# A change to a kernel

A Trainium2 kernel in Tile. Each change is traced through the code before it is run; then its result is given, and at the end why.

## The inputs

From the reference program:

~~~python
D_MODEL = 1024
BATCH = 1
SEQ = 1024
DEPTH = 2
N_A_LAYERS = DEPTH // 2
N_B_LAYERS = DEPTH - N_A_LAYERS
CHUNK = 128
A_WIDTH = 2 * D_MODEL
A_GROUPS = 8
A_GROUP_CH = A_WIDTH // A_GROUPS
HEAD_DIM = 64
N_Q_HEADS = D_MODEL // HEAD_DIM
N_KV_HEADS = 4
Q_PER_KV = N_Q_HEADS // N_KV_HEADS
B_WIDTH = N_Q_HEADS * HEAD_DIM
KV_WIDTH = N_KV_HEADS * HEAD_DIM
WINDOW = 128
BLOCK = 128
EPS = 1e-6
kernel_name = "yoco_gmlp_swa_sink_hybrid"
_drawn_inputs = setup_inputs
def setup_inputs(seed: int = 0) -> dict:
    key = jax.random.key(seed)
    ks = jax.random.split(key, 20)
    f32 = jnp.float32
    nrm = lambda k, shape, scale: jax.random.normal(k, shape, f32) * scale
    x = jax.random.normal(ks[0], (BATCH, SEQ, D_MODEL), f32)
    a_w_in = nrm(ks[1], (N_A_LAYERS, D_MODEL, 3 * A_WIDTH), D_MODEL ** -0.5)
    a_ln_g = 1.0 + nrm(ks[2], (N_A_LAYERS, A_WIDTH), 0.05)
    a_ln_b = nrm(ks[3], (N_A_LAYERS, A_WIDTH), 0.02)
    a_w_s = nrm(ks[4], (N_A_LAYERS, A_GROUPS, CHUNK, CHUNK), CHUNK ** -0.5)
    a_b_s = 1.0 + nrm(ks[5], (N_A_LAYERS, A_GROUPS, CHUNK), 0.1)
    a_w_out = nrm(ks[6], (N_A_LAYERS, A_WIDTH, D_MODEL), A_WIDTH ** -0.5)
    a_pre_g = 1.0 + nrm(ks[7], (N_A_LAYERS, D_MODEL), 0.05)
    a_post_g = 1.0 + nrm(ks[8], (N_A_LAYERS, D_MODEL), 0.05)
    kv_norm_g = 1.0 + nrm(ks[9], (D_MODEL,), 0.05)
    w_k = nrm(ks[10], (D_MODEL, KV_WIDTH), D_MODEL ** -0.5)
    w_v = nrm(ks[11], (D_MODEL, KV_WIDTH), D_MODEL ** -0.5)
    b_w_in = nrm(ks[12], (N_B_LAYERS, D_MODEL, 2 * B_WIDTH), D_MODEL ** -0.5)
    b_sinks = nrm(ks[13], (N_B_LAYERS, N_Q_HEADS), 0.5)
    b_w_out = nrm(ks[14], (N_B_LAYERS, B_WIDTH, D_MODEL), B_WIDTH ** -0.5)
    b_pre_g = 1.0 + nrm(ks[15], (N_B_LAYERS, D_MODEL), 0.05)
    b_post_g = 1.0 + nrm(ks[16], (N_B_LAYERS, D_MODEL), 0.05)
    return {"x": x, "a_w_in": a_w_in, "a_ln_g": a_ln_g, "a_ln_b": a_ln_b, "a_w_s": a_w_s,
            "a_b_s": a_b_s, "a_w_out": a_w_out, "a_pre_g": a_pre_g, "a_post_g": a_post_g,
            "kv_norm_g": kv_norm_g, "w_k": w_k, "w_v": w_v, "b_w_in": b_w_in, "b_sinks": b_sinks,
            "b_w_out": b_w_out, "b_pre_g": b_pre_g, "b_post_g": b_post_g}
def setup_inputs(seed=0):
    import zlib
    import numpy as np
    out = dict(_drawn_inputs(seed))
    spreads = {}
    factors = {'a_ln_b': 5.672}
    for name, (base, spread) in spreads.items():
        noise = np.random.default_rng([zlib.crc32(name.encode()), seed]).standard_normal(out[name].shape)
        drawn = base * np.exp(spread * noise) if base else spread * noise
        out[name] = __import__('jax').numpy.asarray(drawn.astype(out[name].dtype))
    for name, factor in factors.items():
        out[name] = (out[name] * factor).astype(out[name].dtype)
    return out
~~~

## The kernel

This version passes the check below. Parts that the changes do not touch are left out, as marked.

~~~python
from contextlib import ExitStack
import concourse.bass as bass
import concourse.tile as tile
from concourse import mybir
from concourse._compat import with_exitstack
F32 = mybir.dt.float32
F32R = mybir.dt.float32r
BF16 = mybir.dt.bfloat16
U32 = mybir.dt.uint32
AF = mybir.ActivationFunctionType
ALU = mybir.AluOpType
P = 128
D = 1024
S = 1024
TH = 512
NH = S // TH
KT = D // P
AW = 2048
CT = AW // P
G = 8
NB = S // P
EPS = 1e-6
G_PRE, G_LNG, G_LNB, G_KV, G_BPRE = 0, 8, 24, 40, 48
N_GAIN = 56
C_ID, C_BIAS, C_MERGE, C_PREV, C_QS = 0, 128, 640, 768, 896
N_CONST = 898
def step(*gens):
    for g in gens:
        next(g, None)
def chain(*gens):
    for g in gens:
        yield from g
def drain(g):
    for _ in g:
        pass
# ... lines 36 to 55 left out
):
    nc = tc.nc
    PS = bass.MemoryType.PSUM
    big = ctx.enter_context(tc.tile_pool(name="big", bufs=1))
    const = ctx.enter_context(tc.tile_pool(name="const", bufs=1))
    wpool = ctx.enter_context(tc.tile_pool(name="wpool", bufs=2))
    st = ctx.enter_context(tc.tile_pool(name="st", bufs=2))
    psum = ctx.enter_context(tc.tile_pool(name="psum", bufs=4, space=PS))
    dram = ctx.enter_context(tc.tile_pool(name="dram", bufs=1, space=bass.MemoryType.DRAM))
    def bank(tag, name):
        return psum.tile([P, 512], F32, tag=tag, name=name)
    h1d = [[dram.tile([P, D], F32, name=f"h1d{h}_{t}") for t in range(4)] for h in range(NH)]
    gn = const.tile([P, N_GAIN], F32, name="gn")
    nc.scalar.dma_start(out=gn, in_=gains)
    ident = const.tile([P, P], F32, name="ident")
    ones = const.tile([P, P], F32, name="ones")
    nc.vector.memset(ones, 1.0)
    small = const.tile([P, 5], F32, name="small")
# ... lines 74 to 76 left out
    def raw_tile(name):
        return wpool.tile([P, 1024], F32, tag="raw", name=f"raw_{name}", bufs=3)
    def wload(src, name):
        raw = raw_tile(name)
        nc.sync.dma_start(out=raw, in_=src)
        return raw
    def split(hi, lo, src):
        nc.scalar.activation(hi, src, AF.Copy)
        nc.vector.tensor_tensor(lo, src, hi.bitcast(F32), ALU.subtract)
    def split_scaled(hi, lo, src, g):
        nc.scalar.activation(hi, src, AF.Copy, scale=g)
        nc.vector.scalar_tensor_tensor(lo, src, g, hi.bitcast(F32), ALU.mult, ALU.subtract)
    class Weights:
        def __init__(self):
            self.order = []
            q, z = ([(wqz[i, m], "q") for m in range(8)] for i in range(2))
            kv = [(wkv[kp], f"kv{kp}") for kp in range(4)]
            self.order += q + kv + z + kv + q + z
            self.order += [(wo_b[gd, cp], "") for gd in range(2) for cp in range(4)]
            self.raw, self.done, self.at = [], [], 0
        def load(self, i):
            while len(self.raw) <= min(i, len(self.order) - 1):
                n = len(self.raw)
                src, kind = self.order[n]
                self.raw.append(wload(src, f"w{n}"))
        def split(self, i):
            while len(self.done) <= min(i, len(self.order) - 1):
                n = len(self.done)
                self.load(n)
                raw, kind = self.raw[n], self.order[n][1]
                hi = wpool.tile([P, 1024], F32R, tag="whi", name=f"whi{n}")
                lo = wpool.tile([P, 1024], F32R, tag="wlo", name=f"wlo{n}")
                halves = [slice(kk * 512, kk * 512 + 512) for kk in range(2)]
                if kind == "q":
                    rv = raw.rearrange("p (k c) -> p k c", k=KT)
                    g = gn[:, G_BPRE:G_BPRE + KT].unsqueeze(2).broadcast_to([P, KT, P])
                    nc.gpsimd.tensor_tensor(rv, rv, g, ALU.mult)
                if kind[:2] == "kv":
                    for kk, cs in enumerate(halves):
                        split_scaled(hi[:, cs], lo[:, cs], raw[:, cs], gain(G_KV, 2 * int(kind[2:]) + kk))
                else:
                    split(hi, lo, raw)
                self.done.append((hi, lo))
        def get(self):
            self.split(self.at)
            self.at += 1
            return self.done[self.at - 1]
        def ahead(self):
            self.split(self.at)
            self.load(self.at + 1)
    def gain(c, k):
        return gn[:, c + k:c + k + 1]
    weights = Weights()
    def wnext():
        w = weights.get()
        weights.ahead()
        return w
    def mm3(out, a_hi, a_lo, b_hi, b_lo, start, stop):
        nc.tensor.matmul(out, lhsT=a_hi, rhs=b_hi, start=start, stop=False, skip_group_check=True)
        nc.tensor.matmul(out, lhsT=a_hi, rhs=b_lo, start=False, stop=False, skip_group_check=True)
        nc.tensor.matmul(out, lhsT=a_lo, rhs=b_hi, start=False, stop=stop, skip_group_check=True)
    def pair(tag, name):
        return (big.tile([P, KT, TH], F32R, tag=tag + "a", name=name + "_hi"),
                big.tile([P, KT, TH], F32R, tag=tag + "b", name=name + "_lo"))
    def rstd(dst, ss, name, n=4):
        nc.vector.tensor_scalar(dst, ss, 1.0 / D, EPS, ALU.mult, ALU.add)
        nc.gpsimd.tensor_tensor(dst, dst, nhalf[:, :n], ALU.pow)
    def sumsq(acc, src, name):
        j = st.tile([P, src.shape[-1]], BF16, tag="junk", name=f"junk_{name}", bufs=1)
        nc.scalar.activation(j, src, AF.Square, accum_out=acc)
    def load_tok(src, name):
        t = st.tile([P, D], F32, tag="xt", name=name)
        nc.sync.dma_start(out=t, in_=src)
        return t
    def xrow(h, t):
        return x[h * TH + t * P:h * TH + (t + 1) * P, :]
    HT = KT // 2
    def add(out, a, b, op, eng=None):
        (eng or nc.vector).tensor_tensor(out, a, b, op)
    def copy(out, a):
        nc.scalar.activation(out, a, AF.Copy)
    def xrow(h, t):
        return x[h * TH + t * P:h * TH + (t + 1) * P, :]
    class Ring:
        def __init__(self, *places):
            self.places, self.at = places, 0
        def take(self, name):
            self.at += 1
            return self.places[(self.at - 1) % len(self.places)](name)
    def raw_of(pool, tag, bufs):
        return lambda name: pool.tile([P, 1024], F32, tag=tag, name=f"{tag}_{name}", bufs=bufs)
    def pair_of(pool, t, bufs):
        return lambda name: [pool.tile([P, 1024], F32R, tag=t + e, name=f"{t}{e}_{name}", bufs=bufs)
                             for e in ("hi", "lo")]
    def split_piece(ring, src, name):
        hi, lo = (t[:, 0:src.shape[-1]] for t in ring.take(name))
        split(hi, lo, src)
        return hi, lo
    def load(t, src):
        nc.sync.dma_start(out=t, in_=src)
        return t
    def sum_tile(name):
        return st.tile([P, 1024], F32, tag="xt", name=name)
    SLOT = {1: "P2a", 2: "P2b", 6: "P0a", 5: "P0b", 7: "P3a", 4: "P3b"}
    T = {}
    def t_alloc(m):
        if m in SLOT:
            t = big.tile([P, 2, HT, TH], F32R, tag=SLOT[m], name=f"T{m}")
            T[m] = (t[:, 0], t[:, 1])
        else:
            T[m] = tuple(big.tile([P, HT, TH], F32R, tag=f"P1_{i}", name=f"T{m}_{i}") for i in range(2))
    rx = [const.tile([P, 4], F32, name=f"rx{h}") for h in range(NH)]
    r1 = [const.tile([P, 4], F32, name=f"r1_{h}") for h in range(NH)]
    mv = const.tile([P, NB, 2], F32, name="mv")
    ve = const.tile([P, NB], F32, name="ve")
    vd = dram.tile([NB, P, AW], F32, name="vd")
    td = {m: dram.tile([8, P, TH], F32, name=f"td{m}") for m in range(1, 8)}
    def x_stats(h, raws):
        ss = const.tile([P, 4], F32, name=f"ssx{h}")
        for t in range(4):
            xs = load(raws.take(f"xs{h}_{t}"), xrow(h, t))
            sumsq(ss[:, t:t + 1], xs, f"x{h}_{t}")
            if t < 3:
                yield
        rstd(rx[h], ss, f"x{h}")
        yield
    bc = const.tile([P, NH, TH], F32, tag="gpost", name="bc")
    def broadcast_rstd():
        for h in range(NH):
            dg = sum_tile(f"dg{h}")[:, 0:512].rearrange("p (a b) -> p a b", a=4)
            for j in range(4):
                nc.vector.tensor_scalar(dg[:, j], ident, rx[h][:, j:j + 1], None, ALU.mult)
            ps = bank("s", f"bc{h}")
            nc.tensor.matmul(ps, lhsT=ones, rhs=dg.rearrange("p a b -> p (a b)"), start=True, stop=True)
            copy(bc[:, h], ps)
    uv_ctx = ExitStack()
    uv = uv_ctx.enter_context(tc.tile_pool(name="uv", bufs=1, reuse_waits="tile"))
    def shared(i, shape, dtype, name):
        return uv.tile(shape, dtype, tag=f"shared{i}", name=name)
    def v_layer(ahead):
        vp_ctx = ExitStack()
        vp = vp_ctx.enter_context(tc.tile_pool(name="vp", bufs=1, reuse_waits="tile"))
# ... lines 219 to 221 left out
        xa = big.tile([P, 2, HT, TH], F32, tag="P3b", name="xa")
        xb = big.tile([P, HT, TH], F32, tag="P1_1", name="xb")
        tch = big.tile([P, HT, TH], F32, tag="P1_0", name="tch")
        sch = None
        def xload(dst, l, j, k0, n):
            src = xT[(l * HT + k0) * P:(l * HT + k0 + n) * P, j * TH:(j + 1) * TH]
            nc.sync.dma_start(out=dst[:, k0:k0 + n], in_=src.rearrange("(k p) t -> p k t", p=P))
        def g(l, k):
            return gain(G_PRE, l * HT + k)
        def x22(u, name):
            r = raws.take(name).rearrange("p (k t) -> p k t", k=2)
            src = xT[(HT + 2 * u) * P:(HT + 2 * u + 2) * P, TH:2 * TH]
            nc.sync.dma_start(out=r, in_=src.rearrange("(k p) t -> p k t", p=P))
            return r
        def t_split(m, u, src):
            ks = slice(2 * u, 2 * u + 2)
            split(T[m][0][:, ks], T[m][1][:, ks], src)
        def t_prep(m, u):
            if u == 0:
                t_alloc(m)
            ks = (2 * u, 2 * u + 1)
            if m in (1, 2):
                l = m - 1
                src = xa[:, 0] if m == 1 else xb
                for k in ks:
                    split_scaled(T[m][0][:, k], T[m][1][:, k], src[:, k], g(l, k))
            elif m == 5:
                for k in ks:
                    nc.scalar.activation(xa[:, 0, k], xa[:, 0, k], AF.Copy, scale=g(0, k))
                    nc.vector.scalar_tensor_tensor(tch[:, k], xa[:, 1, k], g(0, k), xa[:, 0, k],
                                                   ALU.mult, ALU.subtract)
                t_split(m, u, tch[:, ks[0]:ks[0] + 2])
            elif m == 6:
                r = x22(u, f"x22a{u}")
                for i, k in enumerate(ks):
                    nc.vector.scalar_tensor_tensor(tch[:, k], r[:, i], g(1, k), tch[:, k], ALU.mult, ALU.subtract)
                t_split(m, u, tch[:, ks[0]:ks[0] + 2])
            elif m == 7:
                t = xa[:, 0, ks[0]:ks[0] + 2]
                add(t, tch[:, ks[0]:ks[0] + 2], t, ALU.subtract)
                t_split(m, u, t)
            elif m == 4:
                for k in ks:
                    nc.vector.scalar_tensor_tensor(tch[:, k], xb[:, k], g(1, k), tch[:, k], ALU.mult, ALU.subtract)
                t_split(m, u, tch[:, ks[0]:ks[0] + 2])
            else:
                r = x22(u, f"x22c{u}")
                for i, k in enumerate(ks):
                    split_scaled(T[m][0][:, k], T[m][1][:, k], r[:, i], g(1, k))
        def s_prep(Q, m, u):
            def raw(i, n):
                return load(raws.take(f"{Q}{m}{u}_{i}{n}"), wv_in[2 * Q + i, n])
            name = f"{Q}{m}{u}"
            if m in (1, 2, 4):
                return split_piece(pieces, raw(m // 4, u + 2 * (m > 1)), name)
            s = sch[:, 2 * u:2 * u + 2].rearrange("p a b -> p (a b)")
            if m == 5:
                add(s, raw(1, u), raw(1, 2 + u), ALU.add)
            elif m == 6:
                add(s, s, raw(0, u), ALU.subtract)
            elif m == 7:
                s3 = raw(1, 2 + u)
                add(s3, s3, s, ALU.subtract)
                s = s3
            else:
                add(s, raw(0, 2 + u), s, ALU.subtract)
            return split_piece(pieces, s, name)
        stats = vp.tile([P, NB, 4, 6], F32, name="bst")
        def emit(slot_, i, j, t, Q):
            qd = 2 * Q + i
            nc.vector.bn_stats(stats[:, 4 * j + t, qd], slot_)
            nc.scalar.dma_start(out=vd[4 * j + t, :, qd * 512:(qd + 1) * 512], in_=slot_)
        def done(out, src, i, j, t, Q):
            nc.scalar.activation(out, src, AF.Gelu_apprx_tanh, scale=rx[j][:, t:t + 1])
            emit(out, i, j, t, Q)
        ORDER = (1, 2, 5, 6, 7, 4, 3)
        steps = [(Q, m, u) for Q in range(2) for m in ORDER for u in range(2)]
        ready = {}
        def prep(n):
            nonlocal sch
            if n >= len(steps):
                return
            Q, m, u = steps[n]
            if (m, u) == (5, 0):
                sch = big.tile([P, HT, TH], F32, tag="P1_2", name=f"sch{Q}")
            if Q == 0:
                t_prep(m, u)
            ready[n] = s_prep(Q, m, u)
# ... lines 310 to 336 left out
        for n, (Q, m, u) in enumerate(steps):
# ... lines 338 to 365 left out
            for t in range(4):
# ... lines 367 to 373 left out
                elif m == 6:
                    if t == 0:
                        e6 = big.tile([P, 4, TH], F32, tag="P1_3", name=f"ve6_{Q}")
# ... lines 377 to 386 left out
                elif m == 3:
                    add(e6[:, t], e6[:, t], ps[t], ALU.add)
                    done(e6[:, t], e6[:, t], 0, 1, t, Q)
            late = {6: (a1, 0), 4: (e67, 1)}.get(m) if Q == 0 else None
            if late:
                for t in range(4):
# ... lines 393 to 397 left out
        for t in range(NB):
            nc.vector.bn_aggr(mv[:, t], stats[:, t].rearrange("p a b -> p (a b)"))
        nc.vector.tensor_scalar(ve, mv[:, :, 1], EPS, None, ALU.add)
        nc.gpsimd.tensor_tensor(ve, ve, nhalf[:, 0:1].broadcast_to([P, NB]), ALU.pow)
        vp_ctx.close()
    def uz_layer():
        w = pair_of(wpool, "w", 2)
        def half_of(i):
            def take(name):
                t = shared(i, [P, 2, 1024], F32R, f"uzhilo{i}_{name}")
                return [t[:, 0], t[:, 1]]
            return take
        pieces = Ring(w, half_of(0), w, half_of(1))
        slots, taken = [], [0]
        def slot():
            taken[0] += 1
            return slots[(taken[0] - 1) % len(slots)]
        quads = [(g, zz) for g in range(G) for zz in range(2)]
        raws, ops, acc = {}, {}, {}
        def fetch(q):
            if q < len(quads):
                g, zz = quads[q]
                raws[q] = [wload(wuz_in[zz, 2 * g + i], f"uz{q}_{i}") for i in range(2)]
        def prep1(q):
            if q >= len(quads):
                return
            r0, r1 = raws[q]
            ops[q] = {}
            hi, lo = split_piece(pieces, r0, f"g1_{q}")
            for i, m in enumerate((1, 2)):
                ops[q][m] = (hi[:, i * 512:(i + 1) * 512], lo[:, i * 512:(i + 1) * 512])
        def prep2(q):
            if q >= len(quads):
                return
            r0, r1 = raws[q]
            a11, a12, a21, a22 = (r[:, i * 512:(i + 1) * 512] for r in (r0, r1) for i in range(2))
            f, f2 = sum_tile(f"f{q}"), sum_tile(f"f2_{q}")
            s2, s1 = f[:, 0:512], f[:, 512:1024]
            s3, s4 = f2[:, 0:512], f2[:, 512:1024]
            add(s1, a21, a22, ALU.add, nc.gpsimd)
            add(s2, s1, a11, ALU.subtract, nc.gpsimd)
            hi, lo = split_piece(pieces, f, f"g2_{q}")
            for i, m in enumerate((6, 5)):
                ops[q][m] = (hi[:, i * 512:(i + 1) * 512], lo[:, i * 512:(i + 1) * 512])
            add(s3, a11, a21, ALU.subtract, nc.gpsimd)
            add(s4, a12, s2, ALU.subtract, nc.gpsimd)
            raws[q] = (f2, a22)
        def prep3(q):
            if q >= len(quads):
                return
            f2, a22 = raws.pop(q)
            hi, lo = split_piece(pieces, f2, f"g3_{q}")
            for i, m in enumerate((7, 3)):
                ops[q][m] = (hi[:, i * 512:(i + 1) * 512], lo[:, i * 512:(i + 1) * 512])
            ops[q][4] = split_piece(pieces, a22, f"g4_{q}")
        def product(q, m, ps, first):
            hi, lo = ops[q][m]
            for k in range(HT):
                cs = slice(k * P, (k + 1) * P)
                mm3(ps, hi[:, cs], lo[:, cs], T[m][0][:, k], T[m][1][:, k], first and k == 0, k == HT - 1)
        def scale(s, j):
            add(s, s, bc[:, j], ALU.mult)
        grp = {}
        def group_consts(g):
            d = grp[g] = {}
            d["vg"] = vg = big.tile([P, NB, 256], F32, tag="P1_2", name=f"vg{g}")
            nc.sync.dma_start(out=vg, in_=vd[:, :, g * 256:(g + 1) * 256].rearrange("n p c -> p n c"))
            d["wc"] = wc = up.tile([P, P], F32, tag="wc", name=f"wc{g}", bufs=2)
            nc.sync.dma_start(out=wc, in_=ws_t[:, g])
            bsb = up.tile([P, P], F32, tag="bsb", name=f"bsb{g}", bufs=1)
            nc.sync.dma_start(out=bsb, in_=bs[g * P:(g + 1) * P].partition_broadcast(P))
            nc.gpsimd.affine_select(wc, wc, [[1, P]], ALU.is_ge, 0.0, base=0, channel_multiplier=-1)
            ps = bank("s", f"rb{g}")[:, 0:P]
            nc.tensor.matmul(ps, lhsT=ones, rhs=wc, start=True, stop=True)
            d["t1"] = []
            for i in range(2):
                t1 = up.tile([P, P], F32, tag=f"t1{i}", name=f"t1_{g}{i}", bufs=1)
                nc.vector.scalar_tensor_tensor(t1, ps, gain(G_LNB, 2 * g + i), bsb, ALU.mult, ALU.add)
                d["t1"].append(t1)
        def normalise(g):
            vg = grp[g]["vg"]
            for n in range(NB):
                nc.vector.tensor_scalar(vg[:, n], vg[:, n], mv[:, n, 0:1], ve[:, n:n + 1], ALU.subtract, ALU.mult)
        def spatial(g, i, j):
            d = grp[g]
            ps = bank("s", f"sp{g}{i}{j}")
            psv = ps.rearrange("p (n t) -> p n t", n=4)
            for n in range(4):
                nc.tensor.matmul(psv[:, n], lhsT=d["vg"][:, 4 * j + n, i * P:(i + 1) * P], rhs=d["wc"],
                                 start=True, stop=True)
            nc.vector.scalar_tensor_tensor(psv, psv, gain(G_LNG, 2 * g + i),
                                           d["t1"][i].unsqueeze(1).broadcast_to([P, 4, P]), ALU.mult, ALU.add)
            u = d[0][i, j]
            add(u, u, ps, ALU.mult)
        def finish(g, i, j):
            z = grp[g][1][i, j]
            nc.scalar.activation(z, z, AF.Silu)
            add(z, z, grp[g][0][i, j], ALU.mult)
            m = {(0, 0): 1, (1, 0): 2, (1, 1): 3}.get((i, j))
            if m:
                nc.sync.dma_start(out=td[m][g], in_=z)
        def sums(g):
            z = grp[g][1]
            for m, d, a, b in ((5, (0, 1), (0, 1), (0, 0)), (6, (1, 1), (1, 1), (0, 1)),
                               (7, (0, 0), (1, 1), (0, 0)), (4, (1, 0), (1, 0), (1, 1))):
                add(z[d], z[a], z[b], ALU.subtract, nc.gpsimd)
                nc.sync.dma_start(out=td[m][g], in_=z[d])
        def second(q, c):
            a = bank("s", f"ua{q}")
            product(q, 2, a, True)
            add(c[0, 0], c[0, 0], a, ALU.add)
            scale(c[0, 0], 0)
# ... lines 510 to 516 left out
        up = up_ctx.enter_context(tc.tile_pool(name="up", bufs=1, reuse_waits="tile"))
        more = up.tile([P, 6, TH], F32, name="uz_slots")
        four = big.tile([P, 4, TH], F32, tag="P1_3", name="uz_slots4")
# ... lines 520 to 591 left out
    def post_gain(src, name):
        g = const.tile([P, D], F32, tag="gpost", name=name)
        nc.sync.dma_start(out=g, in_=src.partition_broadcast(P))
        return g
    def yo_alloc(tags, name):
        t = [big.tile([P, 2, D], F32, tag=f"P1_{i}", name=f"{name}_{i}") for i in tags]
        return [t[i // 2][:, i % 2] for i in range(4)]
    def load_tok(src, name):
        t = st.tile([P, D], F32, tag="xt", name=name)
        nc.sync.dma_start(out=t, in_=src)
        return t
    def evac_out(yo, ss, ps, t, gd, gp, name):
        cs = slice(gd * 512, gd * 512 + 512)
        sumsq(ss[:, gd, t:t + 1], ps, f"{name}_{gd}_{t}")
        nc.vector.tensor_tensor(yo[:, cs], ps, gp[:, cs], ALU.mult)
    def chain_a(h, yo, ss, xs=None):
        r = const.tile([P, 4], F32, tag="rpa", name=f"rpa{h}")
        nc.vector.tensor_tensor(r, ss[:, 0], ss[:, 1], ALU.add)
        rstd(r, r, f"pa{h}")
        s1 = const.tile([P, 4], F32, tag="s1", name=f"s1_{h}")
        for t in range(4):
            xt = xs[t] if xs else load_tok(xrow(h, t), f"xa{h}_{t}")
            nc.vector.scalar_tensor_tensor(yo[t], yo[t], r[:, t:t + 1], xt, ALU.mult, ALU.add)
            nc.sync.dma_start(out=h1d[h][t], in_=yo[t])
            sumsq(s1[:, t:t + 1], yo[t], f"h1{h}_{t}")
            yield
        rstd(r1[h], s1, f"h1{h}")
        yield
    def norm_h1(h, n, yo=None):
        for t in range(4):
            if yo is None:
                xt = load_tok(h1d[h][t], f"hb{h}_{t}")
                src = xt
            else:
                xt = st.tile([P, D], F32, tag="xt", name=f"hb{h}_{t}")
                src = yo[t]
            nc.vector.tensor_scalar(xt, src, r1[h][:, t:t + 1], None, ALU.mult)
            yield
            for kq in range(2):
                ps = bank("s", f"nt{h}_{t}_{kq}").rearrange("p (k t) -> p k t", k=4)
                for k in range(4):
                    c = (kq * 4 + k) * P
                    nc.tensor.transpose(ps[:, k], xt[:, c:c + P], ident)
                sl = (slice(None), slice(kq * 4, kq * 4 + 4), slice(t * P, (t + 1) * P))
                split(n[0][sl], n[1][sl], ps)
            yield
    def out_layer():
        op_ctx = ExitStack()
        op = op_ctx.enter_context(tc.tile_pool(name="op", bufs=1, reuse_waits="tile"))
        gp = post_gain(a_post, "gpa")
        sch = op.tile([P, 8, TH], F32, name="scho")
        hl = [big.tile([P, 4, 1024], F32R, tag=t, name=f"ohilo{t}") for t in ("P0a", "P0b")]
        more = [big.tile([P, 4, 1024], F32, tag=t, name=f"oraw{t}") for t in ("P2a", "P2b")]
        w, raw = pair_of(wpool, "w", 2), raw_of(wpool, "raw", 3)
        def at(t, i, n):
            return lambda name: [t[:, j] for j in range(i, i + n)] if n > 1 else t[:, i]
        t_raws = Ring(*[at(more[0], i, 1) for i in range(4)])
        s_raws = Ring(raw, raw, raw, *[at(more[1], i, 1) for i in range(4)])
        t_pieces = Ring(at(hl[0], 0, 2), at(hl[0], 2, 2), at(hl[1], 0, 2))
        s_pieces = Ring(w, at(hl[1], 2, 2), w)
        tmps = Ring(raw_of(op, "tmp", 2))
        def t_prep(m, u):
            t = t_raws.take(f"t{m}{u}")
            load(t.rearrange("p (a b) -> p a b", a=2), td[m][2 * u:2 * u + 2].rearrange("a p b -> p a b"))
            return split_piece(t_pieces, t, f"t{m}{u}")
        def fetch(dst, u, i, l):
            src = wo_a[i, 2 * u:2 * u + 2, :, l * 512:(l + 1) * 512]
            return load(dst.rearrange("p (c d) -> p c d", c=2), src.rearrange("c p d -> p c d"))
        def s_view(u):
            return sch[:, 2 * u:2 * u + 2].rearrange("p a b -> p (a b)")
        def s_prep(m, u):
            i, l = {1: (0, 0), 2: (0, 1), 3: (0, 1), 5: (0, 0), 6: (0, 0)}.get(m, (1, 1))
            r = s_raws.take(f"o{m}{u}")
            fetch(r, u, i, l)
            s = s_view(u)
            if m == 6:
                add(s, s, r, ALU.subtract, nc.gpsimd)
            elif m == 7:
                d = tmps.take(f"o{m}{u}")
                add(d, r, s, ALU.subtract, nc.gpsimd)
                s = d
            elif m == 5:
                d = tmps.take(f"o{m}{u}")
                add(d, s, r, ALU.add)
                s = d
            elif m == 3:
                add(s, r, s, ALU.subtract)
            else:
                s = r
            if m == 2:
                a22 = s_raws.take(f"o1_{u}")
                fetch(a22, u, 1, 1)
                add(s_view(u), s_view(u), a22, ALU.add, nc.gpsimd)
            return split_piece(s_pieces, s, f"s{m}{u}")
        steps = [(m, u) for m in (1, 2, 6, 7, 4, 5, 3) for u in range(4)]
        ready = {}
        def prep(n):
            if n < len(steps):
                ready[n] = (t_prep(*steps[n]), s_prep(*steps[n]))
        yo = [None, None]
        ss = [const.tile([P, 2, 4], F32, name=f"ssa{h}") for h in range(2)]
        side = iter(())
        half = [slice(0, 512), slice(512, 1024)]
        def done(t, i, j, dst):
            sumsq(ss[j][:, i, t:t + 1], dst, f"oa{i}{j}_{t}")
            add(dst, dst, gp[:, half[i]], ALU.mult)
        prep(0)
        prep(1)
        for u in range(4):
            fetch(s_view(u), u, 1, 0)
        for n, (m, u) in enumerate(steps):
            if (m, u) == (4, 0):
                xs = [load(op.tile([P, D], F32, tag="xo", name=f"xo{t}", bufs=2) if t > 1 else
                           st.tile([P, D], F32, tag="xt", name=f"xo{t}"), xrow(0, t)) for t in range(4)]
            if u == 0:
                if m == 1:
                    bank_b = [bank("s", f"ob_{t}") for t in range(4)]
                elif m in (2, 5):
                    bank_c = [bank("mm", f"oc{m}_{t}") for t in range(4)]
            ps = bank_b if m in (1, 6, 7, 4) else bank_c
            (thi, tlo), (shi, slo) = ready.pop(n)
            for kk in range(2):
                cs = slice(kk * 512, kk * 512 + 512)
                k = 2 * u + kk
                for t in range(4):
                    ts_ = slice(kk * 512 + t * P, kk * 512 + (t + 1) * P)
                    mm3(ps[t], thi[:, ts_], tlo[:, ts_], shi[:, cs], slo[:, cs],
                        m in (1, 2, 5) and k == 0, k == 7)
                step(side)
            prep(n + 2)
            if u < 3:
                continue
            for t in range(4):
                if m == 1:
                    if t == 0:
                        yo[0] = yo_alloc((0, 1), "yoa0")
                    copy(yo[0][t][:, half[0]], ps[t])
                elif m == 2:
# ... lines 730 to 740 left out
                elif m == 5:
                    dst = yo[1][t][:, half[1]]
                    add(dst, dst, ps[t], ALU.add)
                    done(t, 1, 1, dst)
                else:
                    dst = yo[1][t][:, half[0]]
                    add(dst, dst, ps[t], ALU.add)
                    done(t, 0, 1, dst)
            if m == 4:
                n0 = pair("P3", "n0")
                side = chain(chain_a(0, yo[0], ss[0], xs), iter(range(2)), norm_h1(0, n0, yo[0]))
        drain(side)
        op_ctx.close()
        return n0, yo[1], ss[1]
    warm = bank("s", "warm")
    for _ in range(11):
        nc.tensor.matmul(warm[:, 0:P], lhsT=ones, rhs=ones, start=True, stop=True)
    nc.scalar.dma_start(out=ident, in_=consts[:, C_ID:C_ID + P])
    uz = uz_layer()
    v_layer(uz)
    drain(uz)
    uv_ctx.close()
    n0, yo, ss = out_layer()
    bp = ctx.enter_context(tc.tile_pool(name="bp", bufs=1))
    bias = bp.tile([P, 4, P], F32, name="bias")
    nc.sync.dma_start(out=bias.rearrange("p a b -> p (a b)"), in_=consts[:, C_BIAS:C_BIAS + 512])
    mrg = bp.tile([P, P], F32, name="mrg")
    nc.sync.dma_start(out=mrg, in_=consts[:, C_MERGE:C_MERGE + P])
    mprev = bp.tile([P, P], F32, name="mprev")
    nc.sync.dma_start(out=mprev, in_=consts[:, C_PREV:C_PREV + P])
    neg = bp.tile([P, P], F32, name="neg")
    nc.vector.memset(neg, -1e30)
    kh = [bp.tile([P, 2, S], F32R, name=f"kh{i}") for i in range(2)]
    kl = bp.tile([P, 2, S], F32R, name="kl")
    qsc = bp.tile([P, 2], F32, name="qsc")
    nc.sync.dma_start(out=qsc, in_=consts[:, C_QS:C_QS + 2])
    snk = bp.tile([P, 4, 4], F32, name="snk")
    nc.sync.dma_start(out=snk.rearrange("p a b -> p (a b)"), in_=sinks.partition_broadcast(P))
    half = [slice(0, 64), slice(64, P)]
    vt = big.tile([P, NB, 256], F32, tag="P1_1", name="vt")
    def qz_tile(h, which, m, n):
        hi, lo = wnext()
        ps = bank("mm", f"qz{h}_{which}_{m}")
        for k in range(KT):
            cs = slice(k * P, (k + 1) * P)
            mm3(ps, hi[:, cs], lo[:, cs], n[0][:, k], n[1][:, k], k == 0, k == KT - 1)
            if k % 2 == 1 and k < KT - 1:
                yield
        return ps
    def q_phase(h, n, q):
        for m in range(8):
            ps = yield from qz_tile(h, 0, m, n)
            for par in range(2):
                rw, ot = half[par], half[1 - par]
                g = qsc[rw, m // 4:m // 4 + 1]
                nc.scalar.activation(q[par][rw, m], ps[rw], AF.Copy, scale=g)
                nc.vector.scalar_tensor_tensor(q[par][ot, m], ps[rw], g, q[par][rw, m].bitcast(F32),
                                               ALU.mult, ALU.subtract)
            yield
    def z_phase(h, n, z, m0, m1):
        for m in range(m0, m1):
            ps = yield from qz_tile(h, 1, m, n)
            zt = z[m // 4]
            nc.scalar.activation(zt[:, m % 4], ps, AF.Copy)
            if m % 2 == 1:
                zs = zt[:, m % 4 - 1:m % 4 + 1]
                nc.scalar.activation(zs, zs, AF.Silu)
            yield
    def kv_phase(h, n):
# ... lines 810 to 828 left out
        for i in range(2):
            for par in range(2):
                rw, ot = half[par], half[1 - par]
                nc.scalar.activation(kh[par][rw, i, hs], pk[i][rw], AF.Copy)
                nc.scalar.activation(kh[par][ot, i, hs], pk[i][rw], AF.Copy)
                nc.vector.tensor_tensor(kl[rw, i, hs], pk[i][rw], kh[par][rw, i, hs].bitcast(F32), ALU.subtract)
            nc.vector.tensor_copy(vt[:, h * 4 + 2 * i:h * 4 + 2 * i + 2].rearrange("p a b -> p (a b)"), pv[i])
    class Unit:
        def __init__(self, b, p, gp, q, z):
            self.b, self.p, self.gp, self.q, self.z = b, p, gp, q, z
            self.id = f"{b}_{p}_{gp}"
        def scores(self):
            b, p, gp, q = self.b, self.p, self.gp, self.q
            bs_ = slice((b % 4) * P, (b % 4 + 1) * P)
            w0 = 0 if b > 0 else P
            pr = bp.tile([P, 4, P + 1], F32, tag="pr", name=f"pr{self.id}", bufs=2)
            mx = bp.tile([P, 2, 2], F32, tag="mx", name=f"mx{self.id}", bufs=2)
            nc.vector.tensor_copy(pr[:, :, P].rearrange("p (a b) -> p a b", a=2),
                                  snk[:, 2 * p:2 * p + 2, 2 * gp:2 * gp + 2])
            pss = []
            for par in range(2):
                pss.append(bank("s", f"s{self.id}_{par}").rearrange("p (g s) -> p g s", g=2))
            ks = slice(b * P - P + w0, (b + 1) * P)
            for g in range(2):
                m = p * 4 + gp * 2 + g
                for par in range(2):
                    nc.tensor.matmul(pss[par][:, g, w0:256], lhsT=q[par][:, m, bs_], rhs=kh[par][:, p, ks],
                                     start=g == 0, stop=False, skip_group_check=True)
            for g in range(2):
                m = p * 4 + gp * 2 + g
                for par in range(2):
                    rw = half[par]
                    nc.tensor.matmul(pss[par][:, g, w0:256], lhsT=q[par][rw, m, bs_], rhs=kl[rw, p, ks],
                                     start=False, stop=g == 1, skip_group_check=True)
            for par in range(2):
                ps = pss[par]
                c = ps[:, :, P:256]
                nc.vector.copy_predicated(c, mrg.bitcast(U32).unsqueeze(1).broadcast_to([P, 2, P]),
                                          ps[:, :, 0:P] if b > 0 else neg.unsqueeze(1).broadcast_to([P, 2, P]))
                kv = 2 * p + par
                for g in range(2):
                    gg = 2 * gp + g
                    nc.vector.tensor_tensor_reduce(pr[:, 2 * par + g, 0:P], c[:, g], bias[:, gg], 4.0 ** -kv,
                                                   snk[:, kv, gg:gg + 1], ALU.add, ALU.max, mx[:, par, g:g + 1])
            nm = bp.tile([P, 2, 2], F32, tag="nm", name=f"nm{self.id}", bufs=2)
            dn = bp.tile([P, 2, 2], F32, tag="dn", name=f"dn{self.id}", bufs=2)
            nc.vector.tensor_scalar(nm, mx, -1.0, None, ALU.mult)
            for i in range(4):
                nc.scalar.activation(pr[:, i], pr[:, i], AF.Exp, bias=nm[:, i // 2, i % 2:i % 2 + 1],
                                     accum_out=dn[:, i // 2, i % 2:i % 2 + 1])
            self.pr, self.dn = pr, dn
        def normalise(self):
            dn, pv = self.dn, self.pr[:, :, 0:P]
            nc.vector.reciprocal(dn, dn)
            nc.vector.tensor_tensor(pv, pv, dn.rearrange("p a b -> p (a b)").unsqueeze(2).broadcast_to([P, 4, P]),
                                    ALU.mult)
        def transposes(self):
            pt = bank("s", f"pt{self.id}")
            for i in range(4):
                nc.tensor.transpose(pt[:, i * P:(i + 1) * P], self.pr[:, i, 0:P], ident)
            ptv = pt.rearrange("p (a b) -> p a b", a=4)
            self.pc = pc = bp.tile([P, 4, P], F32, tag="pc", name=f"pc{self.id}")
            nc.scalar.activation(pc, ptv, AF.Copy)
            nc.gpsimd.affine_select(pc, pc, [[0, 4], [1, P]], ALU.is_ge, 0.0, base=0, channel_multiplier=-1)
            if self.b > 0:
                self.pp = bp.tile([P, 4, P], F32, tag="pp", name=f"pp{self.id}")
                nc.vector.tensor_tensor(self.pp, ptv, mprev.unsqueeze(1).broadcast_to([P, 4, P]), ALU.mult)
        def values(self):
            b, p, gp, q, z = self.b, self.p, self.gp, self.q, self.z
            bs_ = slice((b % 4) * P, (b % 4 + 1) * P)
            o = bank("s", f"o{self.id}")
            for par in range(2):
                kv = 2 * p + par
                rw = slice(par * 64, par * 64 + 64)
                gs = slice(2 * par, 2 * par + 2)
                vs = slice(kv * 64, kv * 64 + 64)
                nc.tensor.matmul(o[rw, 0:256], lhsT=vt[:, b, vs],
                                 rhs=self.pc[:, gs].rearrange("p a b -> p (a b)"), start=True, stop=b == 0)
                if b > 0:
                    nc.tensor.matmul(o[rw, 0:256], lhsT=vt[:, b - 1, vs],
                                     rhs=self.pp[:, gs].rearrange("p a b -> p (a b)"), start=False, stop=True)
            ms = slice(p * 4 + gp * 2, p * 4 + gp * 2 + 2)
            yt = bp.tile([P, 2, P], F32, tag="pp", name=f"yt{self.id}")
            nc.vector.tensor_tensor(yt, o[:, 0:256].rearrange("p (a b) -> p a b", a=2),
                                    z[p][:, gp * 2:gp * 2 + 2, bs_], ALU.mult)
            split(q[0][:, ms, bs_], q[1][:, ms, bs_], yt)
    def attn(h, q, z, fill, total, late=0):
        taken = [0, 0]
        n = 30 if late else 36
        def more():
            taken[0] += 1
            while taken[1] < min(total, total * taken[0] / n) + late * max(0, taken[0] - n):
                taken[1] += 1
                step(fill)
        units = [Unit(b, p, gp, q, z) for p in range(2) for gp in range(2) for b in range(4 * h, 4 * h + 4)]
        for i in range(len(units) + 2):
            if i < len(units):
                units[i].scores()
            if 0 <= i - 2:
                units[i - 2].values()
            if 0 <= i - 1 < len(units):
                units[i - 1].transposes()
            more()
            if i < len(units):
                units[i].normalise()
            more()
    def out_b0(y, yo, gp):
        ss = const.tile([P, 2, 4], F32, tag="ss", name="ssb0")
# ... lines 937 to 952 left out
    def final_rstd(h, t, ss):
        er = const.tile([P, 2], F32, tag="ef", name=f"ef{h}_{t}", bufs=2)
        e, r = er[:, 0:1], er[:, 1:2]
        nc.vector.tensor_scalar(e, ss[:, 0, t:t + 1], 1.0 / D, EPS, ALU.mult, ALU.add)
        nc.vector.tensor_scalar(r, ss[:, 1, t:t + 1], 1.0 / D, e, ALU.mult, ALU.add)
        nc.gpsimd.tensor_tensor(r, r, nhalf[:, 0:1], ALU.pow)
        return r
    def final(h, t, yo, ss, r=None):
        r = final_rstd(h, t, ss) if r is None else r
        xt = load_tok(h1d[h][t], f"hf{h}_{t}")
        for i in range(2):
            cs = slice(i * 512, i * 512 + 512)
            nc.vector.scalar_tensor_tensor(yo[:, cs], yo[:, cs], r, xt[:, cs], ALU.mult, ALU.add)
            if (h, t) == (1, 3) or i == 1:
                cs = cs if (h, t) == (1, 3) else slice(0, D)
                (nc.scalar if (h, t, i) == (1, 3, 1) else nc.sync).dma_start(
                    out=out[h * TH + t * P:h * TH + (t + 1) * P, cs], in_=yo[:, cs])
    def out_b1(y, yo, gp, ss0, yo0):
        ss = const.tile([P, 2, 4], F32, tag="ss", name="ssb1")
# ... lines 972 to 1006 left out
    z0, z1 = ([big.tile([P, 4, TH], F32, tag=f"P1_{2 * i}", name=f"z{h}_{i}") for i in range(2)]
# ... lines 1008 to 1016 left out
    def tail():
        yo = yo_alloc((3, 0), "yb0")
        ss = yield from out_b0(q0, yo, gp)
        yield from out_b1(q1, yo_alloc((1, 2), "yb1"), gp, ss, yo)
# ... lines 1021 to 1025 left out
    def c(a):
        return np.ascontiguousarray(a)
# ... lines 1028 to 1036 left out
    kv = np.concatenate([i["w_k"], i["w_v"]], axis=1)
    kv = kv.reshape(4, 2, P, 512).transpose(0, 2, 1, 3).reshape(4, P, 1024)
# ... lines 1039 to 1059 left out
def kernel(**inputs):
# ... lines 1061 to 1067 left out
    for name, a in _layouts({k: _np.asarray(v) for k, v in inputs.items()}).items():
        arrays[f"in_{name}_dram"] = a
        args.append(nc.dram_tensor(f"in_{name}_dram", a.shape, _mybir.dt.from_np(a.dtype), kind="ExternalInput").ap())
    args.append(nc.dram_tensor("out_0_dram", (S, D), F32, kind="ExternalOutput").ap())
# ... lines 1072 to 1076 left out
~~~

## The check

Each version is built for the chip and then run in the instruction-level simulator with its race detector on. The run must end, and the outputs must be finite and agree with the reference within bounds. A version can fail by a data race, a semaphore race, a deadlock, NaN or inf, wrong values, a read of memory that it has not written, or a refusal by the build. The simulator fills memory that was never written with NaN and refuses most reads of bytes that still belong to an earlier tile. Tile gives a tile its slot at its first write; tiles of one tag take their slots in the order in which the code first writes them, while other ready work may be reordered; a deadlock over slots is found when the kernel is built. The race detector takes semaphore waits and drains, with what follows from them, as order. Queue order serves between TensorE's matmuls and transposes, except in the row-tile case below; on another engine it does not order a compute instruction's write after an earlier compute instruction's read, whatever the distance. It also counts as data races, when nothing orders them, two engines on one PSUM bank and 32-partition quadrant, reads included; two matmuls from different row tiles of one tiling mode into one bank and quadrant; and two Pool instructions in which different Q7 cores both read or both write the same 16 partitions, the cores being counted from each operand's start partition. A wait on an engine's compute instruction covers its earlier compute instructions. Most reads of SBUF or PSUM bytes last written under another tensor's name are refused, padding included.

## Change 1, to the kernel above

~~~diff
--- before.py
+++ after.py
@@ -123,7 +123,7 @@
             return self.done[self.at - 1]
         def ahead(self):
             self.split(self.at)
-            self.load(self.at + 1)
+            self.load(self.at + 2)
     def gain(c, k):
         return gn[:, c + k:c + k + 1]
     weights = Weights()
@@ -434,13 +434,14 @@
             f, f2 = sum_tile(f"f{q}"), sum_tile(f"f2_{q}")
             s2, s1 = f[:, 0:512], f[:, 512:1024]
             s3, s4 = f2[:, 0:512], f2[:, 512:1024]
-            add(s1, a21, a22, ALU.add, nc.gpsimd)
-            add(s2, s1, a11, ALU.subtract, nc.gpsimd)
+            eng = nc.gpsimd if q else nc.vector
+            add(s1, a21, a22, ALU.add, eng)
+            add(s2, s1, a11, ALU.subtract, eng)
             hi, lo = split_piece(pieces, f, f"g2_{q}")
             for i, m in enumerate((6, 5)):
                 ops[q][m] = (hi[:, i * 512:(i + 1) * 512], lo[:, i * 512:(i + 1) * 512])
-            add(s3, a11, a21, ALU.subtract, nc.gpsimd)
-            add(s4, a12, s2, ALU.subtract, nc.gpsimd)
+            add(s3, a11, a21, ALU.subtract, eng)
+            add(s4, a12, s2, ALU.subtract, eng)
             raws[q] = (f2, a22)
         def prep3(q):
             if q >= len(quads):
@@ -646,10 +647,11 @@
         def at(t, i, n):
             return lambda name: [t[:, j] for j in range(i, i + n)] if n > 1 else t[:, i]
         t_raws = Ring(*[at(more[0], i, 1) for i in range(4)])
-        s_raws = Ring(raw, raw, raw, *[at(more[1], i, 1) for i in range(4)])
+        own = [at(more[1], i, 1) for i in range(4)]
+        extra = raw_of(op, "tmp", 2)
+        s_raws = Ring(*(([raw] * 3 + own + [extra] * 2) * 2 + own + [raw] * 3 + [extra] * 2 + [raw] * 1 + own))
         t_pieces = Ring(at(hl[0], 0, 2), at(hl[0], 2, 2), at(hl[1], 0, 2))
-        s_pieces = Ring(w, at(hl[1], 2, 2), w)
-        tmps = Ring(raw_of(op, "tmp", 2))
+        s_pieces = Ring(at(hl[1], 2, 2), w, w)
         def t_prep(m, u):
             t = t_raws.take(f"t{m}{u}")
             load(t.rearrange("p (a b) -> p a b", a=2), td[m][2 * u:2 * u + 2].rearrange("a p b -> p a b"))
@@ -659,21 +661,20 @@
             return load(dst.rearrange("p (c d) -> p c d", c=2), src.rearrange("c p d -> p c d"))
         def s_view(u):
             return sch[:, 2 * u:2 * u + 2].rearrange("p a b -> p (a b)")
-        def s_prep(m, u):
+        summed = {}
+        def s_sum(m, u):
             i, l = {1: (0, 0), 2: (0, 1), 3: (0, 1), 5: (0, 0), 6: (0, 0)}.get(m, (1, 1))
             r = s_raws.take(f"o{m}{u}")
             fetch(r, u, i, l)
             s = s_view(u)
             if m == 6:
-                add(s, s, r, ALU.subtract, nc.gpsimd)
+                add(s, s, r, ALU.subtract)
             elif m == 7:
-                d = tmps.take(f"o{m}{u}")
-                add(d, r, s, ALU.subtract, nc.gpsimd)
-                s = d
+                add(r, r, s, ALU.subtract)
+                s = r
             elif m == 5:
-                d = tmps.take(f"o{m}{u}")
-                add(d, s, r, ALU.add)
-                s = d
+                add(r, s, r, ALU.add)
+                s = r
             elif m == 3:
                 add(s, r, s, ALU.subtract)
             else:
@@ -681,13 +682,18 @@
             if m == 2:
                 a22 = s_raws.take(f"o1_{u}")
                 fetch(a22, u, 1, 1)
-                add(s_view(u), s_view(u), a22, ALU.add, nc.gpsimd)
-            return split_piece(s_pieces, s, f"s{m}{u}")
+                add(s_view(u), s_view(u), a22, ALU.add)
+            summed[m, u] = s
+        def s_prep(m, u):
+            return split_piece(s_pieces, summed.pop((m, u)), f"s{m}{u}")
         steps = [(m, u) for m in (1, 2, 6, 7, 4, 5, 3) for u in range(4)]
         ready = {}
         def prep(n):
             if n < len(steps):
                 ready[n] = (t_prep(*steps[n]), s_prep(*steps[n]))
+            if n + LEAD < len(steps):
+                s_sum(*steps[n + LEAD])
+        LEAD = 3
         yo = [None, None]
         ss = [const.tile([P, 2, 4], F32, name=f"ssa{h}") for h in range(2)]
         side = iter(())
@@ -695,11 +701,16 @@
         def done(t, i, j, dst):
             sumsq(ss[j][:, i, t:t + 1], dst, f"oa{i}{j}_{t}")
             add(dst, dst, gp[:, half[i]], ALU.mult)
+        for n in range(2):
+            s_sum(*steps[n])
+        s_sum(*steps[2])
         prep(0)
         prep(1)
         for u in range(4):
             fetch(s_view(u), u, 1, 0)
         for n, (m, u) in enumerate(steps):
+            if n == len(steps) - 2:
+                weights.load(2)
             if (m, u) == (4, 0):
                 xs = [load(op.tile([P, D], F32, tag="xo", name=f"xo{t}", bufs=2) if t > 1 else
                            st.tile([P, D], F32, tag="xt", name=f"xo{t}"), xrow(0, t)) for t in range(4)]
@@ -718,8 +729,8 @@
                     mm3(ps[t], thi[:, ts_], tlo[:, ts_], shi[:, cs], slo[:, cs],
                         m in (1, 2, 5) and k == 0, k == 7)
                 step(side)
-            prep(n + 2)
             if u < 3:
+                prep(n + 2)
                 continue
             for t in range(4):
                 if m == 1:
@@ -746,6 +757,7 @@
                     dst = yo[1][t][:, half[0]]
                     add(dst, dst, ps[t], ALU.add)
                     done(t, 0, 1, dst)
+            prep(n + 2)
             if m == 4:
                 n0 = pair("P3", "n0")
                 side = chain(chain_a(0, yo[0], ss[0], xs), iter(range(2)), norm_h1(0, n0, yo[0]))
@@ -766,9 +778,7 @@
     nc.sync.dma_start(out=bias.rearrange("p a b -> p (a b)"), in_=consts[:, C_BIAS:C_BIAS + 512])
     mrg = bp.tile([P, P], F32, name="mrg")
     nc.sync.dma_start(out=mrg, in_=consts[:, C_MERGE:C_MERGE + P])
-    mprev = bp.tile([P, P], F32, name="mprev")
-    nc.sync.dma_start(out=mprev, in_=consts[:, C_PREV:C_PREV + P])
-    neg = bp.tile([P, P], F32, name="neg")
+    neg = bp.tile([P, 1], F32, name="neg")
     nc.vector.memset(neg, -1e30)
     kh = [bp.tile([P, 2, S], F32R, name=f"kh{i}") for i in range(2)]
     kl = bp.tile([P, 2, S], F32R, name="kl")
@@ -776,6 +786,7 @@
     nc.sync.dma_start(out=qsc, in_=consts[:, C_QS:C_QS + 2])
     snk = bp.tile([P, 4, 4], F32, name="snk")
     nc.sync.dma_start(out=snk.rearrange("p a b -> p (a b)"), in_=sinks.partition_broadcast(P))
+    nc.vector.tensor_scalar(snk, snk, -1.0, None, ALU.mult)
     half = [slice(0, 64), slice(64, P)]
     vt = big.tile([P, NB, 256], F32, tag="P1_1", name="vt")
     def qz_tile(h, which, m, n):
@@ -868,13 +879,11 @@
                 kv = 2 * p + par
                 for g in range(2):
                     gg = 2 * gp + g
-                    nc.vector.tensor_tensor_reduce(pr[:, 2 * par + g, 0:P], c[:, g], bias[:, gg], 4.0 ** -kv,
-                                                   snk[:, kv, gg:gg + 1], ALU.add, ALU.max, mx[:, par, g:g + 1])
-            nm = bp.tile([P, 2, 2], F32, tag="nm", name=f"nm{self.id}", bufs=2)
+                    nc.vector.tensor_tensor_reduce(pr[:, 2 * par + g, 0:P], c[:, g], bias[:, gg], -(4.0 ** -kv),
+                                                   snk[:, kv, gg:gg + 1], ALU.add, ALU.min, mx[:, par, g:g + 1])
             dn = bp.tile([P, 2, 2], F32, tag="dn", name=f"dn{self.id}", bufs=2)
-            nc.vector.tensor_scalar(nm, mx, -1.0, None, ALU.mult)
             for i in range(4):
-                nc.scalar.activation(pr[:, i], pr[:, i], AF.Exp, bias=nm[:, i // 2, i % 2:i % 2 + 1],
+                nc.scalar.activation(pr[:, i], pr[:, i], AF.Exp, bias=mx[:, i // 2, i % 2:i % 2 + 1], scale=-1.0,
                                      accum_out=dn[:, i // 2, i % 2:i % 2 + 1])
             self.pr, self.dn = pr, dn
         def normalise(self):
@@ -889,10 +898,10 @@
             ptv = pt.rearrange("p (a b) -> p a b", a=4)
             self.pc = pc = bp.tile([P, 4, P], F32, tag="pc", name=f"pc{self.id}")
             nc.scalar.activation(pc, ptv, AF.Copy)
-            nc.gpsimd.affine_select(pc, pc, [[0, 4], [1, P]], ALU.is_ge, 0.0, base=0, channel_multiplier=-1)
             if self.b > 0:
                 self.pp = bp.tile([P, 4, P], F32, tag="pp", name=f"pp{self.id}")
-                nc.vector.tensor_tensor(self.pp, ptv, mprev.unsqueeze(1).broadcast_to([P, 4, P]), ALU.mult)
+                nc.gpsimd.affine_select(self.pp, pc, [[0, 4], [-1, P]], ALU.is_ge, 0.0, base=-1, channel_multiplier=1)
+            nc.gpsimd.affine_select(pc, pc, [[0, 4], [1, P]], ALU.is_ge, 0.0, base=0, channel_multiplier=-1)
         def values(self):
             b, p, gp, q, z = self.b, self.p, self.gp, self.q, self.z
             bs_ = slice((b % 4) * P, (b % 4 + 1) * P)
@@ -908,7 +917,7 @@
                     nc.tensor.matmul(o[rw, 0:256], lhsT=vt[:, b - 1, vs],
                                      rhs=self.pp[:, gs].rearrange("p a b -> p (a b)"), start=False, stop=True)
             ms = slice(p * 4 + gp * 2, p * 4 + gp * 2 + 2)
-            yt = bp.tile([P, 2, P], F32, tag="pp", name=f"yt{self.id}")
+            yt = bp.tile([P, 2, P], F32, tag="yt", name=f"yt{self.id}")
             nc.vector.tensor_tensor(yt, o[:, 0:256].rearrange("p (a b) -> p a b", a=2),
                                     z[p][:, gp * 2:gp * 2 + 2, bs_], ALU.mult)
             split(q[0][:, ms, bs_], q[1][:, ms, bs_], yt)
~~~

### Trace

1. The hunks in order:
 - `ahead`: `self.load(self.at + 2)` instead of `+ 1`. Touches tag "raw" of `wpool`, 3 slots.
 - `prep2` in `uz_layer`: the four adds go to Vector for q = 0. Touches `f`, `f2` (tag "xt").
 - `out_layer` rings: `s_raws` becomes a 32-place list of `raw`, `own` (`more[1]`) and `extra` (tag "tmp", 2 slots). `s_pieces` is reordered.
 - `s_prep` is divided into `s_sum` (fetch and sums, into `summed`) and `s_prep` (split only). Adds move from Pool to Vector, and m = 7 and m = 5 work in place in `r`.
 - `prep` also calls `s_sum(*steps[n + LEAD])`, with `LEAD = 3`.
 - Before the loop, `s_sum` runs for steps 0, 1 and 2, ahead of `prep(0)` and `prep(1)`. `weights.load(2)` is added at n = 26.
 - `prep(n + 2)` moves after the evacuations when u = 3.
 - Attention setup: `mprev` is gone, `neg` is [P, 1], `snk` is negated.
 - Scores: negative scale, `ALU.min`, `nm` gone, `scale=-1.0` in the Exp.
 - `transposes`: `pp` now comes from `pc` by `affine_select`. `yt` gets its own tag.

2. `ahead` and the "raw" slots. After `get`, with at = 1, `split(1)` has consumed raws 0 and 1, and `load(3)` brings in raws 2 and 3. Raw 3 takes the slot of raw 0, which is already split. In general raw at+2 takes the slot of raw at-1, so three slots serve. The `weights.load(2)` at n = 26 takes three slots whose last ring users are takes 23, 24 and 27 (steps 19, 20 and 23). Step 23 is split in `prep(23)`, called at n = 21. That closes.

3. `prep2` for q = 0: `add(s1, a21, a22, ALU.add, eng)` has SBUF operands starting at partition 0, all in F32. This is legal on Vector and its data flow is unchanged.

4. The ring count. `s_sum` takes 4 places for m = 1, 8 for m = 2 (each u takes `r` and `a22`), then 4 for each of 6, 7, 4, 5 and 3, which is 32. The list has 9·2 + 4 + 3 + 2 + 1 + 4 = 32 places, so no place wraps.
 Does a place get rewritten while a `summed` entry still sits in it? `own[0]` serves take 3 (step 3), take 12 (step 8), take 18 (step 14) and take 28 (step 24). `extra` serves takes 7 and 8 (steps 5 and 6), 16 and 17 (steps 12 and 13), and 25 and 26 (steps 21 and 22). Only three summed steps are outstanding beyond the one being split, and every gap is larger than that. The raw takes 9, 10 and 11 belong to steps 6, 7 and 7, and the next raw take, 22, is step 18. That closes.

5. The order of `s_sum` against the writes of `sch`. Here `steps` begins (1,0), (1,1), (1,2), (1,3), (2,0). The lines before the loop run as follows:
 - `for n in range(2): s_sum(*steps[n])` handles (1,0) and (1,1). For m = 1, `s = r`, and `sch` is neither read nor written.
 - `s_sum(*steps[2])` handles (1,2) in the same way.
 - `prep(0)` does `t_prep(1,0)`, `s_prep(1,0)`, and then `s_sum(*steps[3])`, which is (1,3).
 - `prep(1)` does `t_prep(1,1)`, `s_prep(1,1)`, and then, since 1 + 3 = 4, `s_sum(*steps[4])`, which is (2,0).
 - Only then comes `for u in range(4): fetch(s_view(u), u, 1, 0)`.

6. What does `s_sum(2, 0)` do with `sch`? It takes `r`, fetches (0,1), and reaches `else: s = r`. Then `if m == 2:` runs `a22 = s_raws.take(...)`, `fetch(a22, u, 1, 1)` and `add(s_view(u), s_view(u), a22, ALU.add)`.
 The add reads `sch[:, 0:2]`. Who wrote those bytes under that name? `sch = op.tile([P, 8, TH], F32, name="scho")` is made at the top of `out_layer`. Its views occur only in `s_view`, used by the `fetch` loop and by `s_sum`. All printed code that runs before `prep(1)` leaves it unwritten. The add is therefore its first access, and it reads 2·512·4 = 4096 bytes per partition that nothing has filled.

7. Could Tile put the later fetch in front of the add? Dependencies follow the order in which the code issues accesses: the fetch of `s_view(0)` is a write after the add's read and write, so it must wait for the add. Rescheduling cannot reverse that.
 In the old code `prep(2)`, called at n = 0, was the first call after the fetches, and (2,0) was prepared at n = 2, so the sum followed its data. The new lead of three moves that sum to the far side of the fetch loop.

8. What follows at run time? Pool `op` opens after `uv_ctx.close()`, so its bytes are either ones that an earlier pool's tile held or ones never written. Either way the Vector read is of contents not belonging to `scho`. If the simulator went on, the fetch would overwrite `sch[:, 0:2]` with A21 alone, so A22 would be missing from the u = 0 sums used by m = 6, 7, 5 and 3. The read comes earlier than that. The views for u = 1, 2 and 3 are summed from `prep(2)` on, after their fetches, so only u = 0 is touched.

9. The later m's read and update `sch` in order. m = 6 does `add(s, s, r, ALU.subtract)`, giving A21 + A22 − A11. m = 7 puts `r - s` into `r`, m = 5 puts `s + r` into `r`, and m = 3 does `add(s, r, s, ...)`. For each u the `s_sum` calls come in step order, so the lead by itself does not swap them.

10. The moved `prep(n + 2)` at u = 3 only places the preparation after the evacuations. The entry for n + 1 was prepared one trip earlier, so `ready.pop` finds it.

11. Attention signs. `snk` is negated once, before use. `pr` holds −(c + bias)·4^-kv, the reduce takes the minimum from the negated sink, and `mx` is the negated maximum. Exp of −pr + mx gives exp(s − max). The sink column is copied from the negated `snk`, so it agrees. `neg.unsqueeze(1).broadcast_to([P, 2, P])` spreads [P, 1, 1], a legal read.

12. `transposes`. `pp` keeps entries with −1 + p − t ≥ 0, that is key > query, from the unmasked `pc`, and `pc` is masked afterwards. Both run on Pool, all operands start at partition 0, and every core touches only its own partitions. Tile orders the in-place mask after the read. `yt` adds 1 KiB per partition, against 512 bytes from `mprev`, 480 from `neg` and 64 from `nm`, each slot padded to 32 bytes.

13. Forecast: the attention and weight hunks close. The fault is in `prep(1)`, whose `s_sum(2, 0)` reads `sch` before `fetch(s_view(u), u, 1, 0)` first fills it. It happens on every schedule, because program order sets the dependency. It should be met as a read of bytes that were never written or still belong to an earlier tile. NaN on the way, or wrong values from the lost A22, would come only after that.

Verdict before the run: it reads memory that it has not written, or goes out of bounds (chance of passing: 3 in 100).

### Result

The version read memory that it had not written, or went out of bounds.

~~~text
RuntimeError: Attempt to read data for sbuf tensor scho_3837 (id: 350) accessed memory that's potentially conflicting with
  - uzhilo0_g2_15_3628 (line 215, id: 345)
~~~

## Trying a fix

Steps 5 to 8 already found this. The message's `scho_3837` (id 350) is the unfilled `sch`; `uzhilo0_g2_15_3628` (id 345, line 215, the `shared` allocator) is the closed `uv` pool's tile beneath it. The fetches must precede `prep(1)`; moving them keeps the lead of three.

~~~diff
--- before.py
+++ after.py
@@ -706,7 +706,7 @@
         s_sum(*steps[2])
         prep(0)
-        prep(1)
         for u in range(4):
             fetch(s_view(u), u, 1, 0)
+        prep(1)
         for n, (m, u) in enumerate(steps):
             if n == len(steps) - 2:
~~~

The four fetches now write `sch` before `s_sum(2, 0)` adds A22, so the sum follows its data. For their bytes they wait only for earlier `uv` work, which needs nothing from `prep(1)`, so no cycle over slots is expected. No tile or ring take is added. The recount of `s_raws`, the order of the sums and the signs in attention hold; a second fault hidden behind this read remains the main risk. Chance of passing: 90 in 100.

The patched version passed the check.

The run confirms the cure: A21 is in `sch` before the first sum, no second fault showed, and the patched version was not run on a chip. No wait is added beyond this data's own. Given up is a little load order in the code: `prep(1)`'s loads are now written after four fetches. The loop could equally stand before `prep(0)`. The forecast's "wait only for earlier `uv` work" guesses at the left-out pool layout.

## Why change 1 failed

The rule that decides the case, that most reads of bytes still belonging to an earlier tile are refused, comes from the checker. Before the change, `s_prep` made this sum inside `prep(4)`, called at n = 2, after the fetches.

A chip would be harmed too (not run): by the code, the u = 0 sums used by m = 6, 7, 5 and 3 would lack A22.

The trace in hindsight. The forecast was right. Steps 5 and 6 decided it and hold: they ran the preparation calls by hand, and they rest on no left-out line.

Step 2 is false in "`load(3)` brings in raws 2 and 3". The `weights.load(2)` at n = 26 has already loaded raws 0, 1 and 2, so `load(3)` brings in raw 3 alone. Its conclusion about the slots stands.

The result settles the alternative left open in step 8: the bytes belonged to an earlier pool's tile. The 32 ring places and the reuse gaps of step 4 recount correctly.

To carry over. When a change makes a preparation step run further ahead, list which step each call before the main loop now reaches, and check that every buffer this step reads, an in-place update included, has been written by an earlier line.
